# A change to a kernel

A Trainium2 kernel in raw Bass. Each change is traced through the code before it is run; then its result is given, and at the end why.

## The inputs

From the reference program:

~~~python
D_MODEL = 1024
BATCH = 1
SEQ = 256
DEPTH = 2
DEC_BATCH = 8
DEC_SEQ = 4
PAST_LEN = 1024
PAGE_SIZE = 128
C_CONV = 512
CONV_W = 31
N_HEADS = 8
N_KV = 2
HG = N_HEADS // N_KV
HEAD_DIM = 64
CMP_LEN = 32
CMP_STRIDE = 16
CMP_HID = 64
SLC_BLK = 64
N_SEL = 16
WINDOW = 512
ROPE_THETA = 10000.0
WIN_QBLK = 128
SLC_QBLK = 64
D_FF = ((-(-8 * D_MODEL // 3) + 255) // 256) * 256
ALPHA = (2.0 * DEPTH) ** 0.25
BETA = (8.0 * DEPTH) ** -0.25
LN_EPS = 1e-5
MASK_VALUE = -1e30
FORCE_SCORE = 1e4
KV_W = N_KV * HEAD_DIM
SPLIT_SIZES = (C_CONV, C_CONV, N_HEADS * HEAD_DIM, KV_W, KV_W, KV_W, KV_W, KV_W, KV_W, 3 * N_HEADS, D_MODEL, D_MODEL)
D_IN = sum(SPLIT_SIZES)
SCALE = HEAD_DIM ** -0.5
kernel_name = 'hybrid_conformer_nsa_decode_step'
~~~

The reference program's inputs, by name, type and shape:

~~~text
x_prompt: float32 [1, 256, 1024]
x_sample: float32 [8, 4, 1024]
cache_cmp_k: float32 [2, 80, 128, 2, 64]
cache_cmp_v: float32 [2, 80, 128, 2, 64]
cache_slc_k: float32 [2, 80, 128, 2, 64]
cache_slc_v: float32 [2, 80, 128, 2, 64]
state_win_k: float32 [2, 8, 512, 2, 64]
state_win_v: float32 [2, 8, 512, 2, 64]
state_conv: float32 [2, 8, 30, 512]
page_table: int32 [8, 8]
w_in: float32 [2, 1024, 4376]
cmp_pe_k: float32 [2, 32, 64]
cmp_w1_k: float32 [2, 32, 64, 64]
cmp_w2_k: float32 [2, 64, 64]
cmp_pe_v: float32 [2, 32, 64]
cmp_w1_v: float32 [2, 32, 64, 64]
cmp_w2_v: float32 [2, 64, 64]
conv_w: float32 [2, 31, 512]
conv_b: float32 [2, 512]
conv_ln_g: float32 [2, 512]
conv_ln_b: float32 [2, 512]
w_conv_out: float32 [2, 512, 1024]
w_attn_out: float32 [2, 512, 1024]
w_o: float32 [2, 1024, 1024]
ln1_g: float32 [2, 1024]
ln1_b: float32 [2, 1024]
w_gate: float32 [2, 1024, 2816]
w_up: float32 [2, 1024, 2816]
w_down: float32 [2, 2816, 1024]
ln2_g: float32 [2, 1024]
ln2_b: float32 [2, 1024]
~~~

## The kernel

This version passes the check below. Parts that the changes do not touch are left out, as marked.

~~~python
from contextlib import ExitStack
import numpy as np
import concourse.bass as bass
from concourse import mybir
F32 = mybir.dt.float32
F32R = mybir.dt.float32r
I32 = mybir.dt.int32
ALU = mybir.AluOpType
ACT = mybir.ActivationFunctionType
AX = mybir.AxisListType.X
P = 128
DEPTH, D_MODEL, SEQ, DEC_B, DEC_T = 2, 1024, 256, 8, 4
TOK = SEQ + DEC_B * DEC_T
NEW = DEC_B * DEC_T
PAST, PAGE, POOL = 1024, 128, 80
C_CONV, CONV_W = 512, 31
N_HEADS, N_KV, HD = 8, 2, 64
HG = N_HEADS // N_KV
CMP_LEN, STRIDE, SLC_BLK, WINDOW = 32, 16, 64, 512
D_FF = 2816
ALPHA = (2.0 * DEPTH) ** 0.25
EPS = 1e-5
SCALE = HD ** -0.5
MASKED = -1e30
GELU_C = 0.7978845608028654
KD = D_MODEL // P
KC = C_CONV // P
KF = D_FF // P
NCMP_P = (SEQ - CMP_LEN) // STRIDE + 1
NCMP_S = (PAST + DEC_T - CMP_LEN) // STRIDE + 1
PAGES = PAST // PAGE
HALF = SEQ // P
TAIL = CONV_W - 1
CH_IN = 8 + 6 + 4 + 16
CH_MIX = KD
CH_WO = KD
CH_GU = 2 * KF
CH_DOWN = KF
CHUNKS = CH_IN + CH_MIX + CH_WO + CH_GU + CH_DOWN
O_MIX = CH_IN
O_WO = O_MIX + 2 * KD
O_GU = O_WO + KD
O_DOWN = O_GU + 2 * KF
OUTS = O_DOWN + KD
SLOTS = 3
PAIRS = 3
AHEAD = SLOTS + PAIRS
SPLIT = CH_IN + CH_GU
EARLY = 18
LEAD = EARLY + PAIRS
PG_SLOTS = 3
SMALL = {}
_at = 0
for _n, _w in [("conv_w", KC * CONV_W), ("conv_b", KC), ("cg", KC), ("cb", KC), ("g1", KD), ("b1", KD), ("g2", KD),
               ("b2", KD), ("nsa", KD * 24), ("pek", 16), ("pev", 16)]:
    SMALL[_n] = slice(_at, _at + _w)
    _at += _w
N_SMALL = _at
CONST = {}
_at = 0
for _n, _w in [("ident", P), ("turn", P), ("mean_d", P), ("mean_c", P), ("group", P), ("cos", TOK), ("sin", TOK),
               ("causal", 2 * P), ("cmp_mask", HALF * 16), ("seen", HALF), ("new_mask", 2 * NEW), ("win_mask", 4),
               ("head", 8), ("spread", 2 * P), ("own_kv", 2), ("block", 14), ("masked", 14)]:
    CONST[_n] = slice(_at, _at + _w)
    _at += _w
N_CONST = _at
JOBS = [("g", 0)] + [("u", n) for n in range(4)] + [("g", 1)] + [("u", n) for n in range(4, 8)]
C_WIN, C_NW, C_CMP, C_NS, C_SLC, C_END = 0, 512, 544, 608, 640, 1664
def make_constants():
# ... lines 70 to 80 left out
    pos = np.concatenate([np.arange(SEQ), np.tile(PAST + np.arange(DEC_T), DEC_B)]).astype(np.float32)
# ... lines 82 to 105 left out
def decoder_kernel(nc, xT, consts, page_table, weights, small, w1, w2, cmp_pages, slc_pages, win, past_u,
                   yT, kv_out, p_conv_out, s_conv_out, win_out):
    with ExitStack() as ctx:
        def tile(name, *free):
            return ctx.enter_context(nc.sbuf_tensor(name, [P] + list(free), F32))
        class Signal:
            def __init__(self, name, per_layer, unit=1, ahead=True):
                self.ahead = ahead
                self.sem, self.per_layer, self.unit, self.name = ctx.enter_context(nc.semaphore(name)), per_layer, unit, name
                self.count = 0
            def __call__(self, layer, k):
                assert (-self.per_layer if self.ahead else 0) < k <= self.per_layer, (self.name, k)
                return self.sem, layer * (self.per_layer * self.unit) + (self.per_layer * self.ahead + k) * self.unit
            def up(self, instruction):
                self.count += 1
                instruction.then_inc(self.sem, self.unit)
                return self.count
            def begin(self, eng):
                eng.sem_inc(self.sem, self.per_layer * self.unit)
            def end(self):
                assert self.count == self.per_layer, (self.name, self.count, self.per_layer)
        x_hi = ctx.enter_context(nc.sbuf_tensor("x_hi", [P, KD, TOK], F32R))
        x_lo = ctx.enter_context(nc.sbuf_tensor("x_lo", [P, KD, TOK], F32R))
# ... lines 129 to 131 left out
        gate_a = hid[:, 0:KD * TOK].rearrange("p (k t) -> p k t", k=KD)
# ... lines 133 to 135 left out
        resv = res[:, :].rearrange("p (k t) -> p k t", k=KD)
# ... lines 137 to 144 left out
        nsa_hi = ctx.enter_context(nc.sbuf_tensor("nsa_hi", [P, KD, 24], F32R))
        nsa_lo = ctx.enter_context(nc.sbuf_tensor("nsa_lo", [P, KD, 24], F32R))
# ... lines 147 to 152 left out
        KCR, VCR, VSL, VWI, KSL, KWI = range(6)
# ... lines 154 to 181 left out
        w_hi = ctx.enter_context(nc.sbuf_tensor("w_hi", [P, PAIRS, 8, P], F32R))
        w_lo = ctx.enter_context(nc.sbuf_tensor("w_lo", [P, PAIRS, 8, P], F32R))
# ... lines 184 to 186 left out
        table = ctx.enter_context(nc.sbuf_tensor("table", [1, DEC_B * PAGES], I32))
        bank = [ctx.enter_context(nc.psum_tensor("proj%d" % i, [P, 512], F32)) for i in range(2)]
        ps_s = ctx.enter_context(nc.psum_tensor("ps_s", [P, 2, 512], F32))
        ps_w = ctx.enter_context(nc.psum_tensor("ps_w", [P, 512], F32))
        ps_t = ctx.enter_context(nc.psum_tensor("ps_t", [P, 2, 512], F32))
        ps_o = ctx.enter_context(nc.psum_tensor("ps_o", [P, 512], F32))
# ... lines 193 to 196 left out
        def k(name):
            return cst[:, CONST[name]]
        def s(name):
            return sm[:, SMALL[name]]
# ... lines 201 to 204 left out
        def slot_loads(slot, total_, slots):
            return len(range(slot, total_, slots))
# ... lines 207 to 213 left out
        win_stored = Signal("win_stored", 2, 16)
        out_done = Signal("out_done", OUTS)
        down_used = Signal("down_used", CH_DOWN - sum((8 * m + 8) % KF == 0 for m in range(CH_DOWN)))
        gates_done = Signal("gates_done", 1)
# ... lines 218 to 227 left out
        gs_done = Signal("gs_done", 2)
        gsum_done = Signal("gsum_done", 2)
        gt_done = Signal("gt_done", 2)
        gpv_done = Signal("gpv_done", 2)
        us_done = Signal("us_done", 8)
        ut_done = Signal("ut_done", 8)
        upv_done = Signal("upv_done", 8)
        out_read = [Signal("out_read%d" % i, OUTS // 2) for i in range(2)]
        ACT_ORDER, DVE_ORDER, POOL_ORDER = 256, 512, 64
        act_order = Signal("act_order", ACT_ORDER)
        gates_act = Signal("gates_act", 1)
        gates_read = Signal("gates_read", 1)
        xc_ready = Signal("xc_ready", 1)
        hi_ready = Signal("hi_ready", SPLIT)
        bias_half = Signal("bias_half", 1)
        x_hi_ready = Signal("x_hi_ready", 2 * KD)
        v_ready = Signal("v_ready", 2)
        h1_ready = Signal("h1_ready", 5)
        hsq_ready = Signal("hsq_ready", 5)
        hth_ready = Signal("hth_ready", 5)
        cmp_ready = Signal("cmp_ready", 5)
        squared = Signal("squared", 10)
        sd_ready = Signal("sd_ready", 3)
        swish_ready = Signal("swish_ready", 1)
        gexp1 = Signal("gexp1", 2)
        gwin_ready = Signal("gwin_ready", 2)
        gexp2 = Signal("gexp2", 2)
        gpt_act = Signal("gpt_act", 2)
        uexp = Signal("uexp", 8)
        upt_ready = Signal("upt_ready", 8)
        ax_ready = Signal("ax_ready", 2)
        x_ready = Signal("x_ready", 2 * KD)
        ffn_tanh = Signal("ffn_tanh", KF)
        dve_order = Signal("dve_order", DVE_ORDER)
        conv_ready = Signal("conv_ready", 1)
        roped = Signal("roped", 6)
        qs_ready = Signal("qs_ready", 1)
        hs_ready = Signal("hs_ready", 5)
        hin_ready = Signal("hin_ready", 5)
        hg_ready = Signal("hg_ready", 5)
        centered = Signal("centered", 10)
        normed = Signal("normed", 10)
        nsa_ready = Signal("nsa_ready", 1)
        bias_ready = Signal("bias_ready", 1)
        x_lo_ready = Signal("x_lo_ready", 2 * KD)
        x_sum = Signal("x_sum", 1)
        pool_order = Signal("pool_order", POOL_ORDER)
        lo_ready = Signal("lo_ready", SPLIT)
        conv_s_ready = Signal("conv_s_ready", 1)
        conv_act = Signal("conv_act", 1)
        spread_read = Signal("spread_read", 1)
        gneg1 = Signal("gneg1", 2)
        gimp = Signal("gimp", 2)
        gneg2 = Signal("gneg2", 2)
        gp_ready = Signal("gp_ready", 2)
        gpt_dve = Signal("gpt_dve", 2)
        gcopy_ready = Signal("gcopy_ready", 2)
        go_ready = Signal("go_ready", 2)
        us_read = Signal("us_read", 8)
        uneg = Signal("uneg", 8)
        up_ready = Signal("up_ready", 8)
        uo_ready = Signal("uo_ready", 8)
        mixed_ready = Signal("mixed_ready", KD)
        x_in = ctx.enter_context(nc.semaphore("x_in"))
        first_hi = ctx.enter_context(nc.semaphore("first_hi"))
        first_lo = ctx.enter_context(nc.semaphore("first_lo"))
        const_in = ctx.enter_context(nc.semaphore("const_in"))
        table_in = ctx.enter_context(nc.semaphore("table_in"))
        zeroed = ctx.enter_context(nc.semaphore("zeroed"))
        carrier_pe = ctx.enter_context(nc.semaphore("carrier_pe"))
        carrier_sp = ctx.enter_context(nc.semaphore("carrier_sp"))
        y_stored = ctx.enter_context(nc.semaphore("y_stored"))
        def last_out(j):
            if j < CH_IN:
                return j
            j -= CH_IN
            if j < CH_MIX:
                return O_MIX + 2 * j + 1
            j -= CH_MIX
            if j < CH_WO:
                return O_WO + j
            j -= CH_WO
            if j < CH_GU:
                return O_GU + j
            j -= CH_GU
            return O_DOWN + (8 * j + 7) // KF
        def before(i, total_, slots):
            if i >= slots:
                return i - slots, 0
            return max(range(i, total_, slots)), 1
        def split_of(j):
            if j < CH_IN:
                return j
            j -= CH_IN + CH_MIX + CH_WO
            return CH_IN + j if 0 <= j < CH_GU else None
        def last_use(j):
            n = j - (CHUNKS - CH_DOWN)
            if n < 0 or (8 * n + 8) % KF == 0:
                return out_done, last_out(j) + 1
            return down_used, n + 1 - sum((8 * m + 8) % KF == 0 for m in range(n))
        SPLIT_CHUNKS = [j for j in range(CHUNKS) if split_of(j) is not None]
        def page_user(i):
            return (h_done, i + 1) if i < 4 else (gpv_done, (i - 4) // 2 + 1)
        def layers(eng):
            return eng.Fori(0, DEPTH)
        block = ctx.enter_context(nc.Block())
        @block.sync
        def _(sp):
            for sig in chunk_in + [small_in]:
                sig.begin(sp)
            sp.dma_start(resv, xT).then_inc(x_in, 16)
            sp.dma_start(table[:], page_table).then_inc(table_in, 16)
            sp.wait_ge(table_in, 16)
            def wait_alone(sem, value):
                sp.wait_ge(sem, value)
                sp.sem_inc(carrier_sp, 1)
            def load_chunk(layer, j):
                slot = j % SLOTS
                user, back = before(j, CHUNKS, SLOTS)
                if split_of(user) is None:
                    signal, n = last_use(user)
                    sp.wait_ge(*signal(layer, n - back * signal.per_layer))
                else:
                    sp.wait_ge(*lo_ready(layer, split_of(user) + 1 - back * SPLIT))
                chunk_in[slot].up(sp.dma_start(wch[:, slot], weights[bass.ds(layer, 1), j].rearrange(
                    "a p (k n) -> p (a k) n", k=8)))
            def load_pages(layer, i, first=0, n=2 * PAGES):
                slot = i % PG_SLOTS
                if first == 0:
                    user, back = before(i, 8, PG_SLOTS)
                    sig, count = page_user(user)
                    wait_alone(*sig(layer, count - back * sig.per_layer))
                source = cmp_pages if i < 4 else slc_pages
                def load_page(j):
                    page = sp.value_load(table[0:1, bass.ds((i % 4) * 2 * PAGES + j, 1)], min_val=0, max_val=POOL - 1)
                    sp.dma_start(pg[:, slot, bass.ds(j, 1)], source[bass.ds(layer, 1), bass.ds(page, 1)].rearrange(
                        "a b p n -> p (a b) n")).then_inc(pages_in[slot].sem, 16)
                if n < 4:
# ... lines 366 to 371 left out
            def load_window(layer, gr):
                wait_alone(*gpv_done(layer, gr))
                wait_alone(*win_stored(layer, gr))
                win_in.up(sp.dma_start(wn[:], win[bass.ds(layer, 1), 4 * gr:4 * gr + 4].rearrange("a b p n -> p (a b) n")))
            def load_past(layer):
                wait_alone(*conv_s_ready(layer, 0))
                wait_alone(*conv_stored(layer, 0))
                past_in.up(sp.dma_start(u_s[:], past_u[bass.ds(layer, 1)].rearrange("a p c b t -> p (a c) b t")))
# ... lines 380 to 396 left out
            def body(layer, more):
                for j in range(LEAD, CHUNKS):
# ... lines 399 to 405 left out
                    if 0 <= n < 4:
                        load_pages(layer, 7, 4 * n, 4)
                    n = j - (CHUNKS - CH_DOWN - CH_GU) - 1
                    if more and 0 <= n < 6 * PAGES:
                        load_pages(layer + 1, n // (2 * PAGES), n % (2 * PAGES), 1)
# ... lines 411 to 418 left out
            sp.wait_ge(*x_ready(DEPTH - 1, 2 * KD))
            sp.dma_start(yT, resv).then_inc(y_stored, 16)
            sp.wait_ge(y_stored, 16)
            sp.wait_ge(*kv_stored(DEPTH - 1, 1))
# ... lines 423 to 425 left out
        def _(pool):
# ... lines 427 to 437 left out
            def low_part(layer, n):
                j = SPLIT_CHUNKS[n]
                pool.wait_ge(*hi_ready(layer, n + 1))
                raw = wch[:, j % SLOTS].rearrange("p k n -> p (k n)")
                hi = w_hi[:, n % PAIRS].rearrange("p k n -> p (k n)")
                lo = w_lo[:, n % PAIRS].rearrange("p k n -> p (k n)")
                lo_ready.up(nc.gpsimd.tensor_tensor(lo, raw, hi.bitcast(F32), ALU.subtract))
            with layers(pool) as layer:
                for n in range(18 + PAIRS):
                    low_part(layer, n)
                pool.wait_ge(*out_read[1](layer, KC))
                pool.wait_ge(*small_in(layer, 3))
                out = conv[:, :, SEQ:TOK].rearrange("p c (b t) -> p c b t", b=DEC_B)
                def tap_weight(w):
                    return w.unsqueeze(2).unsqueeze(3).broadcast_to([P, KC, DEC_B, DEC_T])
                def do(i):
                    pool.wait_ge(*pool_order(layer, pool_order.up(i)))
# ... lines 455 to 459 left out
                conv_s_ready.up(nc.gpsimd.tensor_tensor(out, out, tap_weight(s("conv_b")), ALU.add))
                for n in range(18 + PAIRS, SPLIT):
                    low_part(layer, n)
                pool.sem_inc(pool_order.sem, POOL_ORDER - pool_order.count)
# ... lines 464 to 467 left out
        def _(pe):
            mm = nc.tensor.matmul
            for sig in (out_done, down_used, gates_turned, gout_turned, gates_done, turned, v_turned, bias_done, h_done, w2_done, stat_done, spread_done, gm_done, gs_done,
                        gsum_done, gt_done, gpv_done, us_done, ut_done, upv_done):
                sig.begin(pe)
            pe.wait_ge(first_lo, KD)
            state = {"out": 0}
            def weight(layer, j):
                slot = j % SLOTS
                pe.wait_ge(*chunk_in[slot](layer, j // SLOTS + 1))
                return wch[:, slot]
            def start_out(layer, o):
                assert o == state["out"]
                state["out"] += 1
                pe.wait_ge(*out_read[o % 2](layer, o // 2))
                return bank[o % 2][:, 0:TOK]
            def project(layer, o, j, moving):
                ps = start_out(layer, o)
                w = weight(layer, j)
                for kb in range(8):
                    last = mm(ps, w[:, kb], moving(kb), start=kb == 0, stop=kb == 7)
                out_done.up(last)
            def project_x(layer, o, j, first):
                ps = start_out(layer, o)
                n = split_of(j)
                pe.wait_ge(*lo_ready(layer, n + 1))
                hi, lo = w_hi[:, n % PAIRS], w_lo[:, n % PAIRS]
                for kb in range(KD):
                    if first is not None:
                        pe.wait_ge(*x_lo_ready(layer, first + kb + 1))
                    mm(ps, hi[:, kb], x_hi[:, kb], start=kb == 0, stop=False)
                    mm(ps, lo[:, kb], x_hi[:, kb], start=False, stop=False)
                    last = mm(ps, hi[:, kb], x_lo[:, kb], start=False, stop=kb == KD - 1)
                out_done.up(last)
            def branch_out(layer, n):
                src = conv if n < KD else attn
                ps = start_out(layer, O_MIX + n)
                w = weight(layer, CH_IN + n // 2)
                for kb in range(4):
                    last = mm(ps, w[:, 4 * (n % 2) + kb], src[:, kb], start=kb == 0, stop=kb == 3)
                out_done.up(last)
            def fill(layer):
                o = state["out"]
                if o < CH_IN:
                    project_x(layer, o, o, None)
                else:
                    if o == O_MIX:
                        pe.wait_ge(*conv_act(layer, 1))
                    branch_out(layer, o - O_MIX)
            def statistics(layer, n, source, mean, ready):
                ps = stat_ps[stat_done.count]
                for kb in range(n):
                    ready(kb)
                    last = mm(ps, mean, source[:, kb], start=kb == 0, stop=kb == n - 1)
                stat_done.up(last)
            def compress(layer, i):
# ... lines 524 to 529 left out
                else:
# ... lines 531 to 535 left out
                    else:
                        pe.wait_ge(*hs_ready(layer, i - 1))
                    ps = (ps_t[:, 0], ps_w)[i % 2]
                    for c in range(2):
                        for sp_ in range(8):
                            moving = pg[:, slot, :, c * P + sp_ * 16:c * P + sp_ * 16 + 16]
                            last = mm(ps[:, 256 * c:256 * c + 256], w1_sb[:, c, sp_], moving, start=sp_ == 0, stop=sp_ == 7)
                h_done.up(last)
            def second(layer, i):
# ... lines 545 to 577 left out
            def unit_probs(u):
                base = (u % 2) * 1056
                return res[:, base:base + 1024].rearrange("p (a n) -> p a n", a=4), res[:, base + 1024:base + 1056]
# ... lines 581 to 593 left out
            def unit_values(layer, u):
                t = u % HALF
                pe.wait_ge(*upt_ready(layer, u + 1))
                mm(ps_o[:, 0:P], vp_cmp[0:32], sq[0:32, 1024:1024 + P], start=True, stop=False, skip_group_check=True)
                for g in range(2):
                    for br in range(2):
                        for kt in range(t + 1):
                            at = ((2 * g + br) * 2 + kt) * P
                            last = mm(ps_o[64 * g:64 * g + 64, 0:P], v_tok[:, br, kt, 64 * g:64 * g + 64], sq[:, at:at + P],
                                      start=False, stop=br == 1 and kt == t, skip_group_check=True)
                upv_done.up(last)
            def pages_of(gr, b):
                return (4 + 2 * gr + b // 2) % PG_SLOTS, (b % 2) * PAGES
# ... lines 607 to 631 left out
            def group_sum(layer, gr):
                pe.wait_ge(*gimp(layer, gr + 1))
                if gr == 0:
                    pe.wait_ge(*spread_read(layer, 1))
                gsum_done.up(mm(ps_g[:, 0:14], k("group"), imp[:, 1, 0:14], start=True, stop=True))
            def group_transpose(layer, gr):
                pe.wait_ge(*gp_ready(layer, gr + 1))
                for i in range(8):
                    pe.transpose(ps_s[:, i // 4, (i % 4) * P:(i % 4) * P + P], res[:, C_SLC + i * P:C_SLC + i * P + P], k("ident"))
                for j in range(4):
                    pe.transpose(ps_w[:, j * P:j * P + P], res[:, C_WIN + j:C_WIN + WINDOW:4], k("ident"))
                gt_done.up(pe.transpose(ps_m[:, 0:P], res[:, C_NW:C_NW + P], k("ident")))
# ... lines 644 to 659 left out
            def group_turn(layer, gr):
                pe.wait_ge(*gcopy_ready(layer, gr + 1))
                gout_turned.up(pe.transpose(ps_o[:, P:2 * P], group_rows, k("ident")))
            with layers(pe) as layer:
# ... lines 664 to 717 left out
                pe.wait_ge(*roped(layer, 6))
                statistics(layer, KC, conv, k("mean_c"), lambda kb: None)
                second(layer, 4)
                fill(layer)
                statistics(layer, KC, sqv, k("mean_c"), lambda kb: pe.wait_ge(*squared(layer, kb // 2 + 1)))
                pe.wait_ge(*centered(layer, 2))
                for gr in range(2):
# ... lines 725 to 733 left out
                    fill(layer)
                    if kind == "u" and n % 4 == 0:
                        group_turn(layer, n // 4)
                    steps[kind][1](layer, n)
                    if at + 1 < len(JOBS):
                        next_kind, m = JOBS[at + 1]
                        steps[next_kind][0](layer, m)
                    fill(layer)
                    steps[kind][2](layer, n)
                pe.wait_ge(*uo_ready(layer, 8))
                for n in range(KD):
                    branch_out(layer, KD + n)
                for which in range(2):
                    if which == 0:
                        for n in range(KD):
                            def mixed(kb, n=n):
                                if n == 0:
                                    pe.wait_ge(*mixed_ready(layer, kb + 1))
                                return gate_a[:, kb]
                            project(layer, O_WO + n, CH_IN + CH_MIX + n, mixed)
                        first = O_WO
                    else:
                        for n in range(2 * KF):
                            project_x(layer, O_GU + n, CH_IN + CH_MIX + CH_WO + n, 0 if n == 0 else None)
                        for n in range(KD):
                            ps = start_out(layer, O_DOWN + n)
                            if n == 0:
                                pe.wait_ge(*out_read[1](layer, O_DOWN // 2))
                            for kb in range(KF):
                                blk = n * KF + kb
                                w = weight(layer, CHUNKS - CH_DOWN + blk // 8) if blk % 8 == 0 or kb == 0 else w
                                last = mm(ps, w[:, blk % 8], hidv[:, kb], start=kb == 0, stop=kb == KF - 1)
                                if blk % 8 == 7 and kb < KF - 1:
                                    down_used.up(last)
                            out_done.up(last)
                        first = O_DOWN
                    def summed(kb):
                        pe.wait_ge(*out_read[(first + kb) % 2](layer, (first + kb) // 2 + 1))
                    statistics(layer, KD, resv, k("mean_d"), summed)
                    statistics(layer, KD, sqv, k("mean_d"), lambda kb: pe.wait_ge(*squared(layer, 3 + 4 * which + kb // 2)))
            for sig in (out_done, down_used, gates_turned, gout_turned, gates_done, turned, v_turned, bias_done, h_done, w2_done, stat_done, spread_done, gm_done, gs_done,
                        gsum_done, gt_done, gpv_done, us_done, ut_done, upv_done):
                sig.end()
        @block.scalar
        def _(act):
            owned = (act_order, gates_act, hi_ready, bias_half, x_hi_ready, gates_read, xc_ready, v_ready, h1_ready, hsq_ready, hth_ready, cmp_ready, squared, sd_ready,
                     swish_ready, gexp1, gwin_ready, gexp2, gpt_act, uexp, upt_ready, ax_ready, x_ready, ffn_tanh)
            for sig in owned + (out_read[0], out_read[1], kv_stored, conv_stored, win_stored):
# ... lines 782 to 784 left out
            for c in range(KD):
                nc.scalar.activation(x_hi[:, c], resv[:, c], ACT.Copy).then_inc(first_hi, 1)
            def high_part(layer, n):
                if n >= SPLIT:
                    return
                user, back = before(n, SPLIT, PAIRS)
                j = SPLIT_CHUNKS[n]
                act.wait_ge(*chunk_in[j % SLOTS](layer, j // SLOTS + 1))
                act.wait_ge(*out_done(layer, last_out(SPLIT_CHUNKS[user]) + 1 - back * OUTS))
                hi_ready.up(nc.scalar.activation(w_hi[:, n % PAIRS].rearrange("p k n -> p (k n)"),
                                                 wch[:, j % SLOTS].rearrange("p k n -> p (k n)"), ACT.Copy))
            def do(out, in_, func, sig=None, wait=True, **kw):
                i = nc.scalar.activation(out, in_, func, **kw)
                sig = sig or act_order
                n = sig.up(i)
                if wait:
                    act.wait_ge(*sig(now["layer"], n))
            def read_out(o, out, func, wait=False, **kw):
                act.wait_ge(*out_done(now["layer"], o + 1))
                i = nc.scalar.activation(out, bank[o % 2][:, 0:TOK], func, **kw)
                i.then_inc(out_read[o % 2].sem, 1)
            def h1_copy(layer, i):
                act.wait_ge(*h_done(layer, i + 1))
                act.wait_ge(*hs_ready(layer, i - 1))
                if i == 4:
                    do(h1[0:64, 0].rearrange("e a b c n -> e (a b c n)")[:, 0:64], ps_w[64:128, 0:64], ACT.Copy, h1_ready)
                    return
                ps = (ps_t[:, 0], ps_w)[i % 2]
                for g in range(2):
                    src = ps[64:128, :].rearrange("e (c m n) -> e c m n", c=2, n=16)[:, :, :, 8 * g:8 * g + 8]
                    dst = h1[0:64, i % 2, :, g, :, 0:64].rearrange("e c b (j n) -> e c b j n", n=8)
                    src = src.rearrange("e c (b j) n -> e c b j n", b=2)
                    for c in range(2):
                        do(dst[:, c], src[:, c], ACT.Copy, h1_ready if g and c else None, wait=g and c)
            def gelu_act(layer, i):
                n = 64 if i == 4 else 512
                hsf = hs[0:64].rearrange("e a b c n -> e (a b c n)")[:, 0:n]
                gf = gel[0:64].rearrange("e a b c n -> e (a b c n)")[:, 0:n]
                act.wait_ge(*hs_ready(layer, i + 1))
                do(gf, hsf, ACT.Square, hsq_ready)
                act.wait_ge(*hin_ready(layer, i + 1))
                do(gf, gf, ACT.Tanh, hth_ready, scale=GELU_C)
            def second_out(layer, i):
                act.wait_ge(*w2_done(layer, i + 1))
                if i == 4:
                    act.wait_ge(*us_done(layer, 0))
                    act.wait_ge(*upv_done(layer, 0))
                    for g in range(2):
                        do(kp_cmp[64 * g:64 * g + 64, 16 * g:16 * g + 16], ps_o[64 * g:64 * g + 64, 0:16], ACT.Copy, scale=0.5, wait=False)
                    do(vp_cmp[0:32].rearrange("p (g d) -> p g d", g=2)[:, 0], ps_o[0:32, 64:128], ACT.Copy,
                       scale=k("own_kv")[0:32, 0:1])
# ... lines 836 to 839 left out
                b = 2 * i
                do(k_cmp[:, b:b + 2], ps_o[:, 0:P].rearrange("p (b n) -> p b n", b=2), ACT.Copy, scale=0.5, wait=False)
                v = ps_o[0:64, P:3 * P].rearrange("p (b n) -> p b n", b=2)
                do(v_misc[32:64, b:b + 2], v[0:32], ACT.Copy, scale=0.5, wait=False)
                do(v_misc[64:95, b:b + 2], v[32:63], ACT.Copy, cmp_ready, scale=0.5)
            def norm_sd_squares(layer, which, source, n):
                for part in range(n // 2):
                    cols = slice(2 * part * TOK, 2 * (part + 1) * TOK)
                    act.wait_ge(*centered(layer, (4 * which - 2 if which else 0) + part + 1))
                    do(sq[:, cols], source[:, cols], ACT.Square, squared, wait=False)
            def norm_sd_root(layer, which):
                act.wait_ge(*stat_done(layer, 2 * which + 2))
                do(rstd, stat_ps[2 * which + 1], ACT.Sqrt, sd_ready, bias=eps[:, 0:1])
            def unit_act(layer, u, part):
# ... lines 854 to 863 left out
                else:
# ... lines 865 to 870 left out
                    dst = sq[:, 0:1024].rearrange("p (a n) -> p a n", a=4)[:, :, 0:n]
                    do(dst, src, ACT.Copy, wait=False)
                    do(sq[0:32, 1024:1024 + P], ps_o[0:32, P:2 * P], ACT.Copy, upt_ready)
            def group_act(layer, gr, part):
# ... lines 875 to 889 left out
            with layers(act) as layer:
                now["layer"] = layer
                fills = iter(range(18, CH_IN))
                def fill_out():
                    o = next(fills, None)
                    if o is None:
                        return
                    dst = gate_a[:, o - 18] if o < 26 else gate_b[:, o - 26]
                    read_out(o, dst, ACT.Tanh, scale=0.5)
                    if o + PAIRS < CH_IN:
                        high_part(layer, o + PAIRS)
                def chunk_read(o):
                    high_part(layer, o + PAIRS)
# ... lines 903 to 913 left out
                for o, dst in zip(range(8, 18), [kv[:, KCR], kv[:, VCR], k_raw[:, 0], kv[:, VSL], k_raw[:, 1], kv[:, VWI]]
                                  + [q_raw[:, c] for c in range(4)]):
                    read_out(o, dst, ACT.Copy)
                    chunk_read(o)
                    if o == 9:
                        act.wait_ge(*gates_turned(layer, 1))
                        do(gates[:], ps_s[:, 0, 0:72].rearrange("p (t n) -> p t n", t=3), ACT.Copy, gates_read)
                act.wait_ge(*bias_done(layer, 1))
                do(h1[0:64, 1].rearrange("e a b c n -> e (a b c n)")[:, 0:4], ps_g[64:128, 0:4], ACT.Copy, bias_half)
                h1_copy(layer, 0)
                gelu_act(layer, 0)
# ... lines 925 to 930 left out
                for c in range(2):
                    for g in range(2):
                        for par in range(2):
                            src = kv[64 * g:64 * g + 64, KCR + c, 0:SEQ].rearrange("p (n s q) -> p q s n", q=2, s=8)[:, par]
                            last = c and g and par
                            do(xc[64 * par:64 * par + 64, c, :, 16 * g:16 * g + 16], src, ACT.Copy, xc_ready if last else None, wait=False)
                h1_copy(layer, 2)
                second_out(layer, 1)
                act.wait_ge(*v_turned(layer, 1))
                do(v_tok[:].rearrange("p a b n -> p (a b n)"), ps_s[:, 0], ACT.Copy, v_ready, wait=False)
                act.wait_ge(*v_turned(layer, 2))
                act.wait_ge(*gpv_done(layer, 0))
                for rows, at in (((0, 32), 0), ((96, 128), P)):
                    src = ps_s[0:32, 1, at:at + P].unsqueeze(1).broadcast_to([32, DEC_B, P])
                    do(v_misc[rows[0]:rows[1]], src, ACT.Copy, v_ready if at else None)
                act.wait_ge(*roped(layer, 2))
                act.dma_start(kv_out[bass.ds(layer, 1)].rearrange("a p c t -> p (a c) t"), kv[:]).then_inc(kv_stored.sem, 16)
# ... lines 948 to 967 left out
                def window_out(gr):
                    act.wait_ge(*win_in(layer, gr + 1))
                    act.dma_start(win_out[bass.ds(layer, 1), 4 * gr:4 * gr + 4].rearrange("a b p n -> p (a b) n"), wn[:]).then_inc(win_stored.sem, 16)
                window_out(0)
                group_act(layer, 0, 0)
                for at, (kind, n) in enumerate(JOBS):
                    if kind == "g":
                        fill_out()
                    fill_out()
                    (group_act if kind == "g" else unit_act)(layer, n, 1)
                    if at + 1 < len(JOBS):
                        next_kind, m = JOBS[at + 1]
                        if next_kind == "g":
                            window_out(m)
                        (group_act if next_kind == "g" else unit_act)(layer, m, 0)
                    fill_out()
                for which in range(2):
                    if which == 0:
                        act.wait_ge(*x_sum(layer, 1))
                        do(res[:], res[:], ACT.Copy, ax_ready, scale=ALPHA)
                        for n in range(CH_IN, CH_IN + PAIRS):
                            high_part(layer, n)
                    else:
                        for i in range(KF):
                            act.wait_ge(*out_done(layer, O_GU + 2 * i + 1))
                            if i >= 2:
                                act.wait_ge(*out_read[0](layer, O_GU // 2 + i - 1))
                            do(act_t[:, i % 2], bank[0][:, 0:TOK], ACT.Tanh, ffn_tanh, wait=False, scale=0.5)
                            high_part(layer, CH_IN + 2 * i + PAIRS)
                            high_part(layer, CH_IN + 2 * i + PAIRS + 1)
                            if i == 2:
                                act.wait_ge(*x_lo_ready(layer, KD))
                                do(res[:], res[:], ACT.Copy, ax_ready, scale=ALPHA)
                    norm_sd_squares(layer, 1 + which, res[:], KD)
                    norm_sd_root(layer, 1 + which)
                    gn, bn = (s("g1"), s("b1")) if which == 0 else (s("g2"), s("b2"))
                    for c in range(KD):
                        if c % 2 == 0:
                            act.wait_ge(*normed(layer, 3 + 4 * which + c // 2))
                        do(resv[:, c], resv[:, c], ACT.Identity, x_ready, scale=gn[:, c:c + 1], bias=bn[:, c:c + 1], wait=False)
                        if c:
                            act.wait_ge(*x_ready(layer, KD * which + c))
                            do(x_hi[:, c - 1], resv[:, c - 1], ACT.Copy, x_hi_ready, wait=False)
                    act.wait_ge(*x_ready(layer, KD * which + KD))
                    do(x_hi[:, KD - 1], resv[:, KD - 1], ACT.Copy, x_hi_ready, wait=True)
                act.sem_inc(act_order.sem, ACT_ORDER - act_order.count)
                act_order.count = ACT_ORDER
# ... lines 1015 to 1017 left out
        def _(dve):
            v = nc.vector
            owned = (dve_order, nsa_ready, bias_ready, x_lo_ready, x_sum, conv_ready, roped, qs_ready, hs_ready, hin_ready, hg_ready, centered, normed, conv_act,
                     spread_read, gneg1, gimp, gneg2, gp_ready, gpt_dve, gcopy_ready, go_ready, us_read, uneg, up_ready, uo_ready, mixed_ready)
            for sig in owned:
                sig.begin(dve)
            for c in range(KD):
                dve.wait_ge(first_hi, c + 1)
                v.tensor_tensor(x_lo[:, c], resv[:, c], x_hi[:, c].bitcast(F32), ALU.subtract).then_inc(first_lo, 1)
            dve.wait_ge(zeroed, 1)
            now = {}
            def do(i, sig=None, wait=True):
                sig = sig or dve_order
                n = sig.up(i)
                if wait:
                    dve.wait_ge(*sig(now["layer"], n))
            def read_out(o, i, wait=True):
                i.then_inc(out_read[o % 2].sem, 1)
                if wait:
                    dve.wait_ge(*out_read[o % 2](now["layer"], o // 2 + 1))
# ... lines 1038 to 1051 left out
            def compress_dve(layer, i, fill=0):
# ... lines 1053 to 1065 left out
                else:
                    ps = (ps_t[:, 0], ps_w)[i % 2]
                    for c in range(2):
                        for g in range(2):
                            src = ps[0:64, 256 * c:256 * c + 256].rearrange("e (m n) -> e m n", n=16)[:, :, 8 * g:8 * g + 8]
                            do(v.scalar_tensor_tensor(
                                out=hs[0:64, c, g].rearrange("e b (j n) -> e (b j) n", n=8), in0=src, scalar=h_bias[0:64, c:c + 1],
# ... lines 1073 to 1090 left out
                else:
                    do(v.scalar_tensor_tensor(out=hgf, in0=gf, scalar=1.0, in1=hsf, op0=ALU.add, op1=ALU.mult), hg_ready)
            def center(layer, which, source, n):
                dve.wait_ge(*stat_done(layer, 2 * which + 1))
                ps = stat_ps[2 * which]
                for part in range(n // 2):
                    two = source[:, 2 * part:2 * part + 2]
                    do(v.tensor_tensor(two, two, ps.unsqueeze(1).broadcast_to([P, 2, TOK]), ALU.subtract), centered, wait=False)
                dve.wait_ge(*centered(layer, centered.count))
            def normalise(layer, which, source, n):
                dve.wait_ge(*sd_ready(layer, which + 1))
                do(v.reciprocal(rstd, rstd))
                for part in range(n // 2):
                    two = source[:, 2 * part:2 * part + 2]
                    do(v.tensor_tensor(two, two, rstd.unsqueeze(1).broadcast_to([P, 2, TOK]), ALU.mult), normed, wait=False)
# ... lines 1106 to 1140 left out
            def unit_out(layer, u):
                c, t = divmod(u, HALF)
                dve.wait_ge(*upv_done(layer, u + 1))
                do(v.tensor_copy(attn[:, c, t * P:t * P + P], ps_o[:, 0:P]), uo_ready)
# ... lines 1145 to 1158 left out
                def every4(first):
                    return res[:, C_CMP + first:C_CMP + first + 53:4]
# ... lines 1161 to 1180 left out
            def group_second(layer, gr):
                dve.wait_ge(*gexp2(layer, gr + 1))
                do(v.reciprocal(total[:, 1:3], total[:, 1:3]))
                do(v.tensor_tensor(share[:, 1:3], total[:, 1:3], gates_s[:, gr, 1:3], ALU.mult))
                do(v.tensor_scalar(res[:, C_NS:C_END], res[:, C_NS:C_END], share[:, 1:2], None, ALU.mult))
                do(v.tensor_scalar(res[:, C_WIN:C_CMP], res[:, C_WIN:C_CMP], share[:, 2:3], None, ALU.mult), gp_ready)
            def group_third(layer, gr):
                dve.wait_ge(*gt_done(layer, gr + 1))
                dve.wait_ge(*upv_done(layer, 4 * gr))
                do(v.tensor_copy(sq[:, 1024:1536], ps_w[:, :]), wait=False)
                do(v.tensor_copy(sq[:, 1536:1664], ps_m[:, 0:P]), gpt_dve)
            def group_copy(layer, gr):
                dve.wait_ge(*gpv_done(layer, gr + 1))
                do(v.tensor_copy(group_rows, ps_o[:, 0:P]), gcopy_ready)
            def group_out(layer, gr):
                if gr == 0:
                    dve.wait_ge(*conv_stored(layer, 2))
                dve.wait_ge(*gout_turned(layer, gr + 1))
                for g in range(2):
                    rows = slice(64 * g, 64 * g + 64)
                    src = ps_o[rows, P:2 * P].rearrange("p (b g h t) -> p g b h t", b=4, g=2, h=HG)[:, g]
                    first = SEQ + 16 * gr
                    dst = attn[rows, :, first:first + 16].rearrange("p h (b t) -> p b h t", b=4)
                    do(v.tensor_copy(dst, src), go_ready if g else None)
            with layers(dve) as layer:
# ... lines 1206 to 1209 left out
                def take_u(c):
                    dve.wait_ge(*out_read[0](layer, c + 1))
                    su = sig_u[:, c % 2]
                    do(v.tensor_scalar(su, su, 0.5, 0.5, ALU.mult, ALU.add))
                    o = 2 * c + 1
                    dve.wait_ge(*out_done(layer, o + 1))
                    do(v.tensor_tensor(u_p[:, c, TAIL:TAIL + SEQ], bank[1][:, 0:SEQ], su[:, 0:SEQ], ALU.mult), wait=False)
                    read_out(o, v.tensor_tensor(u_s[:, c, :, TAIL:], bank[1][:, SEQ:TOK].rearrange("p (b t) -> p b t", b=DEC_B),
                                                su[:, SEQ:TOK].rearrange("p (b t) -> p b t", b=DEC_B), ALU.mult))
# ... lines 1219 to 1271 left out
                def merge(n):
                    gate = (gate_a[:, n] if n < KD else gate_b[:, n - KD])
                    o = O_MIX + n
                    dve.wait_ge(*out_done(layer, o + 1))
                    read_out(o, v.scalar_tensor_tensor(out=gate, in0=gate, scalar=1.0, in1=bank[o % 2][:, 0:TOK],
                                                       op0=ALU.add, op1=ALU.mult))
                def fill_out():
                    o = next(outs)
                    if o >= O_MIX:
                        merge(o - O_MIX)
# ... lines 1282 to 1286 left out
                    if kind == "u" and n % 4 == 0:
                        group_out(layer, n // 4)
                    if kind == "g":
                        fill_out()
                    fill_out()
                    if kind == "g":
                        group_third(layer, n)
                    if at + 1 < len(JOBS):
                        next_kind, m = JOBS[at + 1]
                        (group_first if next_kind == "g" else unit_first)(layer, m)
                    fill_out()
                    (group_copy if kind == "g" else unit_out)(layer, n)
                dve.wait_ge(*ut_done(layer, 8))
                do(v.tensor_tensor(res[:], x_hi[:].rearrange("p k t -> p (k t)").bitcast(F32),
                                   x_lo[:].rearrange("p k t -> p (k t)").bitcast(F32), ALU.add), x_sum)
                for n in range(KD):
                    merge(KD + n)
                    do(v.tensor_tensor(gate_a[:, n], gate_a[:, n], gate_b[:, n], ALU.add), mixed_ready, wait=False)
                for which in range(2):
                    if which == 1:
                        for i in range(KF):
                            o = O_GU + 2 * i
                            dve.wait_ge(*ffn_tanh(layer, i + 1))
                            read_out(o, v.scalar_tensor_tensor(out=act_g[:, i % 2], in0=act_t[:, i % 2], scalar=1.0, in1=bank[0][:, 0:TOK],
                                                               op0=ALU.add, op1=ALU.mult))
                            dve.wait_ge(*out_done(layer, o + 2))
                            read_out(o + 1, v.tensor_tensor(hidv[:, i], act_g[:, i % 2], bank[1][:, 0:TOK], ALU.mult), wait=False)
                    first = O_WO if which == 0 else O_DOWN
                    dve.wait_ge(*ax_ready(layer, which + 1))
                    for n in range(KD):
                        o = first + n
                        dve.wait_ge(*out_done(layer, o + 1))
                        read_out(o, v.scalar_tensor_tensor(out=resv[:, n], in0=bank[o % 2][:, 0:TOK], scalar=0.5, in1=resv[:, n],
                                                           op0=ALU.mult, op1=ALU.add), wait=False)
                    center(layer, 1 + which, resv, KD)
                    normalise(layer, 1 + which, resv, KD)
                    for c in range(KD):
                        dve.wait_ge(*x_hi_ready(layer, KD * which + c + 1))
                        do(v.tensor_tensor(x_lo[:, c], resv[:, c], x_hi[:, c].bitcast(F32), ALU.subtract), x_lo_ready, wait=False)
                    dve.wait_ge(*x_lo_ready(layer, KD * which + KD))
                dve.sem_inc(dve_order.sem, DVE_ORDER - dve_order.count)
                dve_order.count = DVE_ORDER
            for sig in owned:
                sig.end()
def _arrange(a):
    g = {n: np.asarray(v) for n, v in a.items()}
    x = np.concatenate([g["x_prompt"].reshape(SEQ, D_MODEL), g["x_sample"].reshape(NEW, D_MODEL)])
    xT = x.T.reshape(KD, P, TOK).transpose(1, 0, 2)
    def blocks(w):
        return w.reshape(w.shape[0] // P, P, w.shape[1] // P, P).transpose(0, 2, 1, 3)
    weights, small, w1, w2 = [], [], [], []
    for l in range(DEPTH):
        w_in = g["w_in"][l]
        cuts = np.cumsum([C_CONV, C_CONV, 512, P, P, P, P, P, P, 24, D_MODEL])
        ua, ug, q, kc, vc, ks, vs, kw, vw, nsa, ga, gb = np.split(w_in, cuts, axis=1)
# ... lines 1342 to 1346 left out
        for w in (g["w_conv_out"][l], wao):
            chunks.append(blocks(w).transpose(1, 0, 2, 3).reshape(CH_MIX // 2, 8, P, P))
        chunks.append(blocks(g["w_o"][l]).transpose(1, 0, 2, 3))
        gu = np.stack([g["w_gate"][l].reshape(D_MODEL, KF, P), g["w_up"][l].reshape(D_MODEL, KF, P)], 2).reshape(D_MODEL, 2 * D_FF)
# ... lines 1351 to 1353 left out
        def cols(v):
            return v.reshape(-1, P).T
        def halves(w):
            return w.reshape(2, 8, 2, HD, -1).transpose(2, 3, 1, 0, 4).reshape(P, -1)
# ... lines 1358 to 1364 left out
    def cmp_layout(c):
        return c.reshape(DEPTH, POOL, 8, 8, 2, 2, HD).transpose(0, 1, 4, 6, 3, 5, 2).reshape(DEPTH, POOL, P, P)
# ... lines 1367 to 1377 left out
_OUTS = {"yT": (P, KD, TOK), "kv_out": (DEPTH, P, 6, TOK), "p_conv_out": (DEPTH, P, KC, TAIL),
# ... lines 1379 to 1393 left out
def kernel(**inputs):
    import concourse.bacc as bacc
    from concourse.bass_utils import run_bass_kernel_spmd
    arrays = _arrange(inputs)
    nc = bacc.Bacc("TRN2", target_bir_lowering=False, num_devices=1)
    args = {n: nc.dram_tensor(n + "_in", a.shape, mybir.dt.from_np(a.dtype), kind="ExternalInput").ap() for n, a in arrays.items()}
    outs = {n: nc.dram_tensor(n, shape, F32, kind="ExternalOutput").ap() for n, shape in _OUTS.items()}
    decoder_kernel(nc, **args, **outs)
    r = run_bass_kernel_spmd(nc, [{n + "_in": a for n, a in arrays.items()}], core_ids=[0])
    return _restore({n: np.asarray(r.results[0][n]) for n in _OUTS})
~~~

## The check

Each version is built for the chip and then run in the instruction-level simulator with its race detector on. The run must end, and the outputs must be finite and agree with the reference within bounds. A version can fail by a data race, a semaphore race, a deadlock, NaN or inf, wrong values, a read of memory that it has not written, or a refusal by the build. The simulator fills memory that was never written with NaN and refuses most reads of bytes that still belong to an earlier tile.

## Change 1, to the kernel above

~~~diff
--- before.py
+++ after.py
@@ -45,7 +45,7 @@
 SLOTS = 3
 PAIRS = 3
 AHEAD = SLOTS + PAIRS
-SPLIT = CH_IN + CH_GU
+SPLIT = CH_IN + CH_WO + CH_GU
 EARLY = 18
 LEAD = EARLY + PAIRS
 PG_SLOTS = 3
@@ -240,7 +240,7 @@
         xc_ready = Signal("xc_ready", 1)
         hi_ready = Signal("hi_ready", SPLIT)
         bias_half = Signal("bias_half", 1)
-        x_hi_ready = Signal("x_hi_ready", 2 * KD)
+        x_hi_ready = Signal("x_hi_ready", 3 * KD)
         v_ready = Signal("v_ready", 2)
         h1_ready = Signal("h1_ready", 5)
         hsq_ready = Signal("hsq_ready", 5)
@@ -269,7 +269,7 @@
         normed = Signal("normed", 10)
         nsa_ready = Signal("nsa_ready", 1)
         bias_ready = Signal("bias_ready", 1)
-        x_lo_ready = Signal("x_lo_ready", 2 * KD)
+        x_lo_ready = Signal("x_lo_ready", 3 * KD)
         x_sum = Signal("x_sum", 1)
         pool_order = Signal("pool_order", POOL_ORDER)
         lo_ready = Signal("lo_ready", SPLIT)
@@ -318,8 +318,8 @@
         def split_of(j):
             if j < CH_IN:
                 return j
-            j -= CH_IN + CH_MIX + CH_WO
-            return CH_IN + j if 0 <= j < CH_GU else None
+            j -= CH_IN + CH_MIX
+            return CH_IN + j if 0 <= j < CH_WO + CH_GU else None
         def last_use(j):
             n = j - (CHUNKS - CH_DOWN)
             if n < 0 or (8 * n + 8) % KF == 0:
@@ -481,12 +481,6 @@
                 state["out"] += 1
                 pe.wait_ge(*out_read[o % 2](layer, o // 2))
                 return bank[o % 2][:, 0:TOK]
-            def project(layer, o, j, moving):
-                ps = start_out(layer, o)
-                w = weight(layer, j)
-                for kb in range(8):
-                    last = mm(ps, w[:, kb], moving(kb), start=kb == 0, stop=kb == 7)
-                out_done.up(last)
             def project_x(layer, o, j, first):
                 ps = start_out(layer, o)
                 n = split_of(j)
@@ -746,15 +740,11 @@
                 for which in range(2):
                     if which == 0:
                         for n in range(KD):
-                            def mixed(kb, n=n):
-                                if n == 0:
-                                    pe.wait_ge(*mixed_ready(layer, kb + 1))
-                                return gate_a[:, kb]
-                            project(layer, O_WO + n, CH_IN + CH_MIX + n, mixed)
+                            project_x(layer, O_WO + n, CH_IN + CH_MIX + n, 0 if n == 0 else None)
                         first = O_WO
                     else:
                         for n in range(2 * KF):
-                            project_x(layer, O_GU + n, CH_IN + CH_MIX + CH_WO + n, 0 if n == 0 else None)
+                            project_x(layer, O_GU + n, CH_IN + CH_MIX + CH_WO + n, KD if n == 0 else None)
                         for n in range(KD):
                             ps = start_out(layer, O_DOWN + n)
                             if n == 0:
@@ -987,16 +977,21 @@
                         do(res[:], res[:], ACT.Copy, ax_ready, scale=ALPHA)
                         for n in range(CH_IN, CH_IN + PAIRS):
                             high_part(layer, n)
+                        for c in range(KD):
+                            act.wait_ge(*mixed_ready(layer, c + 1))
+                            do(x_hi[:, c], gate_a[:, c], ACT.Copy, x_hi_ready, wait=False)
+                        for n in range(CH_IN + PAIRS, CH_IN + CH_WO + PAIRS):
+                            high_part(layer, n)
                     else:
                         for i in range(KF):
                             act.wait_ge(*out_done(layer, O_GU + 2 * i + 1))
                             if i >= 2:
                                 act.wait_ge(*out_read[0](layer, O_GU // 2 + i - 1))
                             do(act_t[:, i % 2], bank[0][:, 0:TOK], ACT.Tanh, ffn_tanh, wait=False, scale=0.5)
-                            high_part(layer, CH_IN + 2 * i + PAIRS)
-                            high_part(layer, CH_IN + 2 * i + PAIRS + 1)
+                            high_part(layer, CH_IN + CH_WO + 2 * i + PAIRS)
+                            high_part(layer, CH_IN + CH_WO + 2 * i + PAIRS + 1)
                             if i == 2:
-                                act.wait_ge(*x_lo_ready(layer, KD))
+                                act.wait_ge(*x_lo_ready(layer, 2 * KD))
                                 do(res[:], res[:], ACT.Copy, ax_ready, scale=ALPHA)
                     norm_sd_squares(layer, 1 + which, res[:], KD)
                     norm_sd_root(layer, 1 + which)
@@ -1299,9 +1294,15 @@
                 dve.wait_ge(*ut_done(layer, 8))
                 do(v.tensor_tensor(res[:], x_hi[:].rearrange("p k t -> p (k t)").bitcast(F32),
                                    x_lo[:].rearrange("p k t -> p (k t)").bitcast(F32), ALU.add), x_sum)
+                def low_features(c, n, source):
+                    dve.wait_ge(*x_hi_ready(layer, n + 1))
+                    do(v.tensor_tensor(x_lo[:, c], source[:, c], x_hi[:, c].bitcast(F32), ALU.subtract), x_lo_ready, wait=False)
                 for n in range(KD):
                     merge(KD + n)
                     do(v.tensor_tensor(gate_a[:, n], gate_a[:, n], gate_b[:, n], ALU.add), mixed_ready, wait=False)
+                    if n:
+                        low_features(n - 1, n - 1, gate_a)
+                low_features(KD - 1, KD - 1, gate_a)
                 for which in range(2):
                     if which == 1:
                         for i in range(KF):
@@ -1321,9 +1322,8 @@
                     center(layer, 1 + which, resv, KD)
                     normalise(layer, 1 + which, resv, KD)
                     for c in range(KD):
-                        dve.wait_ge(*x_hi_ready(layer, KD * which + c + 1))
-                        do(v.tensor_tensor(x_lo[:, c], resv[:, c], x_hi[:, c].bitcast(F32), ALU.subtract), x_lo_ready, wait=False)
-                    dve.wait_ge(*x_lo_ready(layer, KD * which + KD))
+                        low_features(c, KD * (which + 1) + c, resv)
+                    dve.wait_ge(*x_lo_ready(layer, KD * (which + 2)))
                 dve.sem_inc(dve_order.sem, DVE_ORDER - dve_order.count)
                 dve_order.count = DVE_ORDER
             for sig in owned:
~~~

### Trace

1. The diff, hunk by hunk.
 - `SPLIT` becomes `CH_IN + CH_WO + CH_GU` = 34 + 8 + 44 = 86 (was 78). It sizes `hi_ready` and `lo_ready`.
 - `x_hi_ready` and `x_lo_ready` go from 16 to 24 counts per layer.
 - `split_of` maps chunks 42..49 (W_o) to split indices 34..41, and chunks 50..93 to 42..85.
 - `project` is removed.
 - The W_o loop on PE uses `project_x` with `first=0`; gate/up uses `first=KD`.
 - Scalar: after the `res` copy and high parts 34..36, it copies `gate_a` into `x_hi` on `mixed_ready`, then issues high parts 37..44. The FFN high-part indices shift by 8, and the wait at `i == 2` becomes `x_lo_ready(layer, 2 * KD)`.
 - Vector: `low_features` is added and called inside the merge loop one step behind, then once after it.
 - Vector tail: the residual split goes through `low_features` with `KD * (which + 1) + c`.

2. Numbers used below. KF = 22, so CHUNKS = 34 + 8 + 8 + 44 + 22 = 116. O_MIX = 34, O_WO = 50, O_GU = 58, O_DOWN = 102. SLOTS = 3, PAIRS = 3. Mix chunks are 34..41, and W_o chunks are 42..49.

3. Counts of the split pairs. Vector and Scalar each raise their x signals 8 (features) + 8 (`which` 0) + 8 (`which` 1) = 24 times per layer, matching 3 * KD. High parts after index 33: 34..36, then 37..44, then 45+2i and 46+2i for i = 0..21. At i = 20 they are 85 and 86, and 86 is stopped by `if n >= SPLIT: return`. Thus 86 in all. Pool runs `range(18 + PAIRS, SPLIT)` up to 85. Counts agree.

4. Is slot reuse right with 86 not divisible by 3? `before(0, 86, 3)` gives 84, `before(1, ...)` gives 85, `before(2, ...)` gives 83, all with back = 1. They share the slot by residue, and `high_part` waits for `out_done` at `last_out(SPLIT_CHUNKS[user]) + 1 - back * OUTS`. Correct for every residue.

5. Are the bytes of `x_hi` free when features replace x? The last x projection is out 33, which precedes every mix output. Scalar waits `x_sum(layer, 1)` before its section, so Vector's read of `x_hi` and `x_lo` is over. The copy reads `gate_a[:, c]` after `mixed_ready(c + 1)`. On PE, the gate/up loop's `first=KD` waits on x_lo counts 9..16, the second batch. Closed by those lines. The overwrite of `x_hi` by the `which` 0 residual comes after `normed`, which follows statistics on all W_o outputs, so PE has finished with the features.

6. Does the new wait on Vector close a cycle? The lines on Vector:
 `merge(KD + n)`; then `do(... mixed_ready, wait=False)`; then `if n: low_features(n - 1, n - 1, gate_a)`, which begins with `dve.wait_ge(*x_hi_ready(layer, n + 1))` where its own `n` is the feature index.
 Trip n = 0: merge(8), no low part. Trip n = 1: merge(9), then `low_features(0, 0, gate_a)` waits `x_hi_ready(layer, 1)`. In layer 0 that is semaphore value 24 + 1 = 25, with 24 from `begin`. Vector cannot reach merge(10) before Scalar raises it once.

7. When does Scalar raise it? In program order: wait `x_sum`, copy `res`, `high_part(34)`, `high_part(35)`, `high_part(36)`, then the first `do(x_hi[:, 0], gate_a[:, 0], ..., x_hi_ready)`. The waits sit in Scalar's own stream, so each high part must get past its waits first.
 `high_part(34)`: `SPLIT_CHUNKS[34]` = 42, waiting chunk 42 in slot 0. `high_part(35)`: chunk 43, slot 1, `chunk_in[1](layer, 15)`. `high_part(36)`: chunk 44, slot 2. Before the change indices 34..36 were chunks 50..52, but Vector's merges did not wait for Scalar then.

8. When does chunk 42 arrive? `load_chunk(layer, 42)` has user 39, `split_of(39)` is None (39 - 42 = -3), so `last_use(39)` gives `out_done` at `last_out(39) + 1`. `last_out(39)` = O_MIX + 2 * 5 + 1 = 45, so the wait is for 46 outputs. Output 45 is `branch_out(11)`. Its `start_out` waits `out_read[1](layer, 22)`: 22 odd outputs read, the last being 43, which is merge(9). Merge(9) is done in trip n = 1 before the block. Output 44 likewise needs output 42, merge(8), done. So chunk 42 loads and `high_part(34)` passes.

9. When does chunk 43 arrive? User 40, `split_of(40)` None, `last_out(40)` = 34 + 2 * 6 + 1 = 47, so SP waits for `out_done` at 48 outputs. Output 47 is `branch_out(13)`; PE must first do output 46, `branch_out(12)`. `start_out(46)` waits `out_read[0](layer, 23)`: 23 even outputs read, 0 through 44. Output 44 is read only by merge(10). That is trip n = 2 on Vector, which stands behind `low_features(0, ...)`.
 The ring:
 - Vector waits `x_hi_ready` 1, from Scalar.
 - Scalar waits chunk 43 in `high_part(35)`, from SP.
 - SP waits out 47, from PE.
 - PE waits the read of out 44, from Vector.
 Each wait precedes the increment that would free the next, on its own stream.

10. Could something break the ring? The signals' head start is one layer's counts and the values for layer 0 are offset by it, so it gives no slack. `x_hi_ready` is raised elsewhere only in the residual tail, which comes later on Scalar. The initial x split uses `first_hi`, not this signal. Chunk 43 is past LEAD = 21, so it belongs to the loop `for j in range(LEAD, CHUNKS)` in `body`, which is partly left out; but whatever calls the printed `load_chunk` meets its wait, and slot 1 holds chunk 40 until PE uses it. Bank depth is two, alternating `bank[o % 2]`, so PE cannot run farther ahead of Vector. The merges of 8..15 are all in the printed loop, and PE's `branch_out(layer, KD + n)` loop matches. Nothing opens it.

11. The remaining places. `project` carried the `weight` wait for W_o chunks; `project_x` has `lo_ready`, which follows `hi_ready`, which follows `chunk_in`, so that wait is covered. SP's wait for the user of slots after W_o becomes `lo_ready`, and Pool's raw read follows Scalar's. Operand dtypes repeat the existing hi/lo form: F32R outputs in SBUF, an F32 view through `bitcast`. No SBUF tile is added.

12. Weighing. Races and indices close on the lines above. The four-engine ring of step 9 uses only fixed program order and counts, so it does not depend on timing; it is met in layer 0 in the mix section, before any output is complete. The forecast is a hang, with Vector at `x_hi_ready`, Scalar at chunk 43, SP at `out_done`, and PE at `out_read[0]`.

Verdict before the run: it deadlocks (chance of passing: 3 in 100).

### Result

The version deadlocked.

~~~text
DeadlockException: Deadlock detected!
simulate(): machine quiescent with 7 timeline(s) still parked — deadlock:
  Core 0: ACT waits for SP, SP waits for PE, PE waits for ACT.
  The program has branches, so an instruction said to be still to come may never run.
  Core 0: ACT is stuck at I-8590 (EventSemaphore, just before kernel.py:784): chunk_in1 (Sem101) is 848 and must be >= 864. SP I-705 (DMACopy, kernel.py:352) adds 16 on each pass of its loop, and SP is stuck in that loop at I-1498; 70 more instructions would add to it.
  Core 0: SP is stuck at I-1498 (DMACopy, kernel.py:352): out_done (Sem112) is 156 and must be >= 158. PE I-4199 (Matmult, kernel.py:494) adds 1 on each pass of its loop, and PE is stuck in that loop at I-5949; 109 more instructions would add to it.
  Core 0: PE is stuck at I-5949 (EventSemaphore, just before kernel.py:501): out_read0 (Sem132) is 77 and must be >= 78. ACT I-7940 (Activation, kernel.py:794) adds 1 on each pass of its loop, and ACT is stuck in that loop at I-8590; 54 more instructions would add to it.
  Core 0: PL is stuck at I-3908 (TensorTensor, kernel.py:444): hi_ready (Sem138) is 121 and must be >= 122. ACT I-7922 (Activation, kernel.py:784) adds 1 on each pass of its loop, and ACT is stuck in that loop at I-8590; 85 more instructions would add to it.
  Core 0: DVE is stuck at I-10599 (TensorTensor, kernel.py:1299): x_hi_ready (Sem140) is 24 and must be >= 25. ACT I-8598 (Activation, kernel.py:787) would add 1, but comes 5 instructions after I-8590, where ACT is stuck; 23 more instructions would add to it.
~~~

## Trying a fix

Step 9's ring: ACT `chunk_in1` 848 of 864 (chunk 43), SP `out_done` 156 of 158, PE `out_read0` 77 of 78, DVE `x_hi_ready` 24 of 25. PE's missing read is DVE's merge(10), not the ACT instruction named. The feature copies must precede Scalar's W_o high parts.

~~~diff
--- before.py
+++ after.py
@@ -976,10 +976,8 @@
                         act.wait_ge(*x_sum(layer, 1))
                         do(res[:], res[:], ACT.Copy, ax_ready, scale=ALPHA)
-                        for n in range(CH_IN, CH_IN + PAIRS):
-                            high_part(layer, n)
                         for c in range(KD):
                             act.wait_ge(*mixed_ready(layer, c + 1))
                             do(x_hi[:, c], gate_a[:, c], ACT.Copy, x_hi_ready, wait=False)
-                        for n in range(CH_IN + PAIRS, CH_IN + CH_WO + PAIRS):
+                        for n in range(CH_IN, CH_IN + CH_WO + PAIRS):
                             high_part(layer, n)
                     else:
~~~

Each copy now waits only for `mixed_ready`, whose merges need mix outputs and no high part from 34 up, so Vector reaches merge(10) and chunk 43 can load. High parts 34 to 44 keep their order and the total of 86. W_o outputs start after the copies, and `high_part(37)` needs only output 50. The remaining risk is a left-out wait on the enlarged signals or a fault in a later section; both look unlikely. Chance of passing: 88 in 100.

The patched version passed the check.

The run confirms that the ring is gone and that the counts hold in simulation; the patched version was not run on a chip. It cures the fault and keeps the whole split. "must precede" is too strong: part 34 passed ahead of the copies, and part 35 needs only copies 0 and 1 first, so the patch orders more than the ring requires. "needs only output 50" is false: `high_part(37)` also waits for chunk 45, hence `lo_ready` 35. The forecast guesses at left-out waits.

## Why change 1 failed

The rule is the code's: no wait may stand ahead of an increment it depends on. Before the change the merge loop had no wait on Scalar, so Vector freed the banks whatever Scalar waited for in its high parts from 34 up. A chip would hang too (not run), since the ring stands on semaphore waits that no increment can meet; the Trainium skill, in "Debugging Trainium Hangs", lists unsatisfiable semaphore waits among the usual causes of a hang.

The trace in hindsight. The forecast of a hang was right. Step 9 decided it, with steps 6 to 8 leading in. `hi_ready` at 121 = 86 + 35 confirms that part 34 passed and part 35 did not, as steps 8 and 9 said. Step 3's total for the high parts and step 10's view of `body` rested partly on left-out lines; the message settles the latter, since SP is stuck at a chunk load. The races and indices closed in steps 4, 5 and 11 agree with the patched version, which keeps those lines and passed, though for the chip that settles nothing.

To carry over. When a change adds a wait on another engine, follow that engine's stream up to the awaited increment, and check that no earlier wait there, such as one for a chunk load, needs, directly or through other engines, something that the waiting engine does only after the new wait, such as a PSUM bank read in a later trip of its loop.
